# A change to a kernel

A Trainium2 kernel in raw Bass. Each change is traced through the code before it is run; then its result is given, and at the end why.

## The inputs

From the reference program:

~~~python
D_MODEL = 1024
BATCH = 1
SEQ = 2048
DEPTH = 2
EPS = 1e-6
GLA_HEADS = 4
GLA_DK = 64
GLA_DV = 128
GLA_GATE_RANK = 16
GLA_TAU = 16.0
GLA_CHUNK = 64
GLA_WIDTH = GLA_HEADS * GLA_DV
MLA_HEADS = 4
MLA_Q_RANK = 256
MLA_KV_RANK = 128
MLA_NOPE = 128
MLA_ROPE = 64
MLA_V = 128
MLA_QBLOCK = 128
MLA_WIDTH = MLA_HEADS * MLA_V
ROPE_THETA = 10000.0
SG_GROUPS = 8
SG_WIDTH = 2 * D_MODEL
SG_CHUNK = 128
N_EVEN = (DEPTH + 1) // 2
N_ODD = DEPTH // 2
EVEN_SPLITS = (GLA_HEADS * GLA_DK, GLA_HEADS * GLA_DK, GLA_WIDTH, GLA_GATE_RANK, GLA_GATE_RANK, GLA_WIDTH,
               MLA_Q_RANK, MLA_KV_RANK, MLA_ROPE, MLA_WIDTH)
EVEN_IN = sum(EVEN_SPLITS)
ODD_IN = 3 * SG_WIDTH
kernel_name = "hybrid_gla_mla_gmlp_encoder"
_drawn_inputs = setup_inputs
def setup_inputs(seed: int = 0) -> dict:
    key = jax.random.key(seed)
    ks = jax.random.split(key, 32)
    nrm = lambda k, shape, s: jax.random.normal(k, shape, jnp.float32) * s
    gain = lambda k, shape: 1.0 + nrm(k, shape, 0.02)
    D = D_MODEL
    x = nrm(ks[0], (BATCH, SEQ, D), 1.0)
    c = nrm(ks[1], (BATCH, D), 1.0)
    positions = jnp.arange(SEQ, dtype=jnp.int32)[None, :] + jax.random.randint(ks[2], (BATCH, 1), 0, 1024, jnp.int32)
    return {
        "x": x,
        "c": c,
        "positions": positions,
        "w_mod": nrm(ks[3], (DEPTH, D, 3 * D), 0.5 * D ** -0.5),
        "b_mod": nrm(ks[4], (DEPTH, 3 * D), 0.1),
        "g_pre": gain(ks[5], (DEPTH, D)),
        "g_post": gain(ks[6], (DEPTH, D)),
        "w_in_e": nrm(ks[7], (N_EVEN, D, EVEN_IN), D ** -0.5),
        "gla_w_gate_f": nrm(ks[8], (N_EVEN, GLA_GATE_RANK, GLA_HEADS * GLA_DK), GLA_GATE_RANK ** -0.5),
        "gla_b_gate_f": nrm(ks[9], (N_EVEN, GLA_HEADS * GLA_DK), 0.5),
        "gla_w_gate_b": nrm(ks[10], (N_EVEN, GLA_GATE_RANK, GLA_HEADS * GLA_DK), GLA_GATE_RANK ** -0.5),
        "gla_b_gate_b": nrm(ks[11], (N_EVEN, GLA_HEADS * GLA_DK), 0.5),
        "gla_g_norm": gain(ks[12], (N_EVEN, GLA_DV)),
        "mla_g_q": gain(ks[13], (N_EVEN, MLA_Q_RANK)),
        "mla_w_uq": nrm(ks[14], (N_EVEN, MLA_Q_RANK, MLA_HEADS * (MLA_NOPE + MLA_ROPE)), MLA_Q_RANK ** -0.5),
        "mla_g_kv": gain(ks[15], (N_EVEN, MLA_KV_RANK)),
        "mla_w_ukv": nrm(ks[16], (N_EVEN, MLA_KV_RANK, MLA_HEADS * (MLA_NOPE + MLA_V)), MLA_KV_RANK ** -0.5),
        "w_out_e": nrm(ks[17], (N_EVEN, GLA_WIDTH + MLA_WIDTH, D), (GLA_WIDTH + MLA_WIDTH) ** -0.5),
        "w_in_o": nrm(ks[18], (N_ODD, D, ODD_IN), D ** -0.5),
        "sg_g_norm": gain(ks[19], (N_ODD, SG_WIDTH)),
        "sg_b_norm": nrm(ks[20], (N_ODD, SG_WIDTH), 0.02),
        "sg_w_s": nrm(ks[21], (N_ODD, SG_GROUPS, SG_CHUNK, SG_CHUNK), SG_CHUNK ** -0.5),
        "sg_b_s": 1.0 + nrm(ks[22], (N_ODD, SG_GROUPS, SG_CHUNK), 0.1),
        "w_out_o": nrm(ks[23], (N_ODD, SG_WIDTH, D), SG_WIDTH ** -0.5),
    }
def setup_inputs(seed=0):
    import zlib
    import numpy as np
    out = dict(_drawn_inputs(seed))
    spreads = {}
    factors = {'g_pre': 3.381,
     'g_post': 6.079,
     'gla_g_norm': 8.0,
     'mla_g_q': 8.0,
     'mla_g_kv': 8.0,
     'sg_g_norm': 8.0,
     'sg_b_norm': 8.0,
     'sg_b_s': 2.708}
    for name, (base, spread) in spreads.items():
        noise = np.random.default_rng([zlib.crc32(name.encode()), seed]).standard_normal(out[name].shape)
        drawn = base * np.exp(spread * noise) if base else spread * noise
        out[name] = __import__('jax').numpy.asarray(drawn.astype(out[name].dtype))
    for name, factor in factors.items():
        out[name] = (out[name] * factor).astype(out[name].dtype)
    return out
~~~

## The kernel

This version passes the check below. Parts that the changes do not touch are left out, as marked.

~~~python
from contextlib import ExitStack
import numpy as np
import concourse.bass as bass
from concourse import mybir
F32 = mybir.dt.float32
F32R = mybir.dt.float32r
I32 = mybir.dt.int32
ALU = mybir.AluOpType
ACT = mybir.ActivationFunctionType
AX = mybir.AxisListType.X
ds = bass.ds
P = 128
D = 1024
S = 2048
KD = D // P
NT = S // P
NB = S // 512
EPS = 1e-6
TAU = 16.0
GH, DK, DV, RANK = 4, 64, 128, 16
MH, NOPE, ROPE, MV = 4, 128, 64, 128
# ... lines 22 to 31 left out
T_GA, T_GK, T_GQ, T_GV, T_CQ, T_CKV, T_GZ, T_MZ = 0, 1, 2, 5, 9, 11, 12, 16
O_RKR = 2 * RANK
N_TILES = 20
# ... lines 35 to 39 left out
def emit(nc, a, out):
    def scratch(name, shape):
        return nc.dram_tensor(name, shape, F32, kind="Internal").ap()
    projT = scratch("projT", (N_TILES, P, S))
    cumT = scratch("cumT", (4, P, S))
    mixT = scratch("mixT", (KD, P, S))
    q_all = scratch("q_all", (2, P, MH * S))
# ... lines 47 to 51 left out
    with ExitStack() as ctx:
        def sem(name):
            return ctx.enter_context(nc.semaphore(name))
        def at(name, off, shape, dt=F32):
            return nc.alloc_sbuf_tensor_at(name, shape, dt, offset=off)
        K = 1024
# ... lines 58 to 67 left out
        zero = at("zero", base + 1632 + 8 * K, [P, 8])
# ... lines 69 to 90 left out
        PS = ctx.enter_context(nc.psum_tensor("PS", [P, 8, 512], F32))
# ... lines 92 to 117 left out
        def mod_load(sp, n):
            half, k = n // KD, n % KD
# ... lines 120 to 124 left out
        def mod_sum(dve, n):
            half, k = n // KD, n % KD
# ... lines 127 to 155 left out
        def norm_load(sp, l, groups):
            src = a["x"] if l == 0 else x1
            for g in groups:
# ... lines 159 to 166 left out
                dst = xt[:, g % 2, :, :] if l == 0 else (xt4 if g == 4 else xt5)[:, :, :]
# ... lines 168 to 257 left out
        s_pev = sem("s_pev")
# ... lines 259 to 278 left out
        NBLK = 4 * N_TILES
# ... lines 280 to 386 left out
        NG = 8
# ... lines 388 to 481 left out
        s_las = [sem("s_las0"), sem("s_las1")]
# ... lines 483 to 586 left out
        vv = at("vv", X0 + 65 * K, [P, GH * DV])
        st = at("st", X0 + 67 * K, [P, 2, 2, DV])
# ... lines 589 to 595 left out
        s_bs = sem("s_bs")
# ... lines 597 to 615 left out
        def back_store_v(sp, n):
            sp.wait_ge(s_bv, n + 1)
            sp.dma_start(gla_vs[NT - 1 - n, :, 0:GH * DV], vv[:, :]).then_inc(s_bvs, 16)
# ... lines 619 to 624 left out
        def back_values(act, n):
# ... lines 626 to 629 left out
            act.activation(vv[:, :], PS[:, 7, :], ACT.Copy).then_inc(s_bv, 1)
        def back_start(dve):
            dve.wait_ge(s_gst, 32 * NG)
            dve.wait_ge(s_gtot, 2 * NG + 1)
            dve.memset(st[:, :, :, :], 0.0).then_inc(s_bs, 2)
# ... lines 635 to 643 left out
        def back_state(dve, n):
            dve.wait_ge(s_bc, n + 1)
            dve.wait_ge(s_bs, 2 + 2 * n)
            if n:
                dve.wait_ge(s_bss[(n + 1) % 2], 16 * ((n + 1) // 2))
            for p in range(2):
                dve.scalar_tensor_tensor(st[:, 1 - n % 2, p, :], st[:, n % 2, p, :], gtot[:, 2 + p, NT - 1 - n:NT - n],
                                         PS[:, 6, (2 + p) * DV:(3 + p) * DV], ALU.mult, ALU.add).then_inc(s_bs, 1)
        def back_turn(pe, n):
            pe.wait_ge(s_bk, n + 1)
            if n:
                pe.wait_ge(s_bkT, n)
                pe.wait_ge(s_bv, n)
                pe.wait_ge(s_bs, 2 + 2 * n)
            for p in range(2):
                pe.transpose(PS[:, 6, p * P:(p + 1) * P], kt[:, p, :], ident[:, :])
            for h in range(GH):
                mm = pe.transpose(PS[:, 7, h * P:(h + 1) * P], vt[:, h, :], ident[:, :])
            mm.then_inc(s_bt, 1)
        def back_contribution(pe, n):
            pe.wait_ge(s_bkT, n + 1)
            pe.wait_ge(s_bv, n + 1)
            if n:
                pe.wait_ge(s_bs, 2 + 2 * n)
            for h in range(GH):
                r = slice(DK * (h % 2), DK * (h % 2) + DK)
                mm = pe.matmul(PS[r, 6, (2 + h // 2) * DV:(3 + h // 2) * DV], kfT[:, h * DK:(h + 1) * DK],
                               vv[:, h * DV:(h + 1) * DV], start=True, stop=True)
            mm.then_inc(s_bc, 1)
        Y_BACK = NU - NT
        def proj_sp(sp):
# ... lines 675 to 686 left out
            level_kq(sp, 0, 0)
            level_fe(sp, 1, 0)
            for y in range(NU):
# ... lines 690 to 696 stand in the diff
                    lat_consts(sp)
                    pos_load(sp, 0)
                if y == NU - 1:
                    sp.wait_ge(s_pb, 8 + NBLK - 2)
# ... lines 701 to 703 left out
                if y == NU - 1:
# ... lines 705 to 707 left out
                    main_vs(sp, 1)
# ... lines 709 to 711 left out
                if y == 0:
                    for tp in ((0, 1), (1, 0)):
                        level_kq(sp, *tp)
# ... lines 715 to 724 stand in the diff
                if n >= 0 and n + 2 < NT:
                    back_decay(sp, n + 2)
                if 3 <= y < NU - 1:
# ... lines 728 to 733 left out
        def proj_act(act):
# ... lines 735 to 738 left out
            for y in range(NU):
# ... lines 740 to 744 left out
                        back_factors(act, n + 1)
                    back_values(act, n)
                if y == NU - 1:
# ... lines 748 to 753 stand in the diff
                if 2 <= y < NU - 1:
                    level_across(act, y - 2)
        def proj_dve(dve):
# ... lines 757 to 775 left out
        def proj_pool(pool):
# ... lines 777 to 780 left out
            pool.wait_ge(s_pb, 8 + NBLK - 2)
            for p in range(2):
                pool.memset(qf[p][:, :, :, :], 0.0).then_inc(s_gm, 1)
# ... lines 784 to 797 left out
        M0 = H0
        m_fe = [at("m_fe%d" % s, M0 + 8 * s * K, [P, 2, 2, P]) for s in range(4)]
        m_kq = [at("m_kq%d" % s, M0 + (8 * s + 2) * K, [P, 2, 2, P]) for s in range(4)]
        attT = [at("attT%d" % s, M0 + (8 * s + 4) * K, [P, GH, P]) for s in range(4)]
        m_z = [at("m_z%d" % s, M0 + o * K, [P, GH, P]) for s, o in enumerate((6, 14, 38, 53))]
        m_vs = [at("m_vs%d" % s, M0 + (32 + 8 * s) * K, [P, GH * DV + 2 * DV]) for s in range(4)]
        m_x = [at("m_x%d" % p, M0 + (35 + 8 * p) * K, [P, 3, 2, P]) for p in range(2)]
        osq = at("osq", M0 + 22 * K, [P, GH * P])
        orr = at("orr", M0 + 46 * K, [P, GH * P])
        m_kf = at("m_kf", M0 + 51 * K, [P, 2, 2, P])
        m_st = at("m_st", M0 + 30 * K, [P, 2, 2, DV])
        m_kT = [at("m_kT%d" % p, M0 + (55 + 8 * p) * K, [P, 2 * P]) for p in range(2)]
        og = at("og", M0 + 59 * K, [P, 2, GH, P])
        qf = [at("qf%d" % p, M0 + (64 + 8 * p) * K, [P, 2, GH, P]) for p in range(2)]
# ... lines 812 to 818 left out
        krs = at("krs", M0 + 95 * K, [P, S])
        krl = at("krl", M0 + 103 * K, [P, S], F32R)
        kr32 = at("kr32", M0 + 103 * K, [P, S])
# ... lines 822 to 832 left out
        cosb = at("cosb", M0 + 171 * K, [P, 2, 512])
        sinb = at("sinb", M0 + 175 * K, [P, 2, 512])
        turns = at("turns", M0 + 179 * K, [P, 512])
        mturn = at("mturn", M0 + 181 * K, [P, 512])
# ... lines 837 to 839 left out
        ang0 = at("ang0", M0 + 145 * K, [P, 512])
        turns0 = at("turns0", M0 + 147 * K, [P, 512])
        mturn0 = at("mturn0", M0 + 149 * K, [P, 512])
# ... lines 843 to 852 left out
        s_krl, E_krl = s_gst, 32 * NG
# ... lines 854 to 859 left out
        s_pss = sem("s_pss")
# ... lines 861 to 869 left out
        s_qn = [sem("s_qn0"), sem("s_qn1")]
        s_qr = [sem("s_qr0"), sem("s_qr1")]
# ... lines 872 to 875 left out
        s_mkt = sem("s_mkt")
        s_mkT = sem("s_mkT")
        s_mc = sem("s_mc")
# ... lines 879 to 886 left out
        s_mgz = sem("s_mgz")
        s_mst = [sem("s_mst0"), sem("s_mst1")]
        s_mzl, E_mzl = s_ll, 16 * NT
        s_mla, E_mla = s_lk, 16 * NT // 2
        s_wqr, E_wqr = s_bl[0], 32 * NT
        s_fold, E_fold = s_bl[1], 16 * NT
        def blk(tb):
            return slice(tb * 512, (tb + 1) * 512)
# ... lines 895 to 904 left out
        def lat_load(sp, tb):
            if tb >= 2:
                sp.wait_ge(s_pl[tb % 2], 32)
            sp.dma_start(cq32[:, :, blk(tb)], projT[T_CQ:T_CQ + 2, :, blk(tb)].rearrange("n p c -> p n c")).then_inc(s_pl[tb % 2], 16)
            sp.dma_start(ck32[:, blk(tb)], projT[T_CKV, :, blk(tb)]).then_inc(s_pl[tb % 2], 16)
        def pos_load(sp, tb):
            if tb:
                sp.wait_ge(s_ang, N_ANG * (tb - 1) + 1)
            sp.dma_start((posi if tb else pos0)[:, :], a["pos"][:, blk(tb)].broadcast_to([P, 512])).then_inc(s_pos, 16)
# ... lines 914 to 916 left out
            sp.dma_start(mcol[:, 5:6], a["gkv"]).then_inc(s_rot, 16)
        def lat_weights(sp):
# ... lines 919 to 929 stand in the diff
            sp.dma_start(q_all[0, :, n * S + tb * 512:n * S + (tb + 1) * 512], nst[:, n % 2, :]).then_inc(s_qn[n % 2], 16)
        def rope_store(sp, tb, r):
            sp.wait_ge(s_qd, 6 * tb + 3 * r + 3)
            for h in range(2):
                c = (2 * r + h) * S + tb * 512
                for half in range(2):
                    sp.dma_start(q_all[1, half * ROPE:(half + 1) * ROPE, c:c + 512], rst[h * ROPE:(h + 1) * ROPE, r, :]
                                 ).then_inc(s_qr[r], 16)
# ... lines 938 to 943 stand in the diff
                nope_store(sp, (t - 2) // 4, (t - 2) % 4)
            for r in range(2):
# ... lines 946 to 956 left out
        def lat_weights_act(act):
            act.wait_ge(s_rot, 48)
            act.wait_ge(s_wqr, E_wqr + 16)
            for k in range(2):
                act.activation(wqh[:, k, 512:], wq[:, k, :], ACT.Identity, bias=zero[:, 0:1], scale=mcol[:, 3 + k:4 + k]).then_inc(s_pwh, 1)
            for k in range(2):
                act.wait_ge(s_fold, E_fold + k + 1)
                act.activation(wqh[:, k, 0:512], PS[:, 3 + 2 * k, :], ACT.Identity, bias=zero[:, 0:1], scale=mcol[:, 3 + k:4 + k]
                               ).then_inc(s_pwh, 1)
        def lat_weights_dve(dve):
            dve.wait_ge(s_rot, 48)
            for k in range(2):
                dve.wait_ge(s_pwh, k + 1)
                dve.scalar_tensor_tensor(wql[:, k, 512:], wq[:, k, :], mcol[:, 3 + k:4 + k], wqh[:, k, 512:].bitcast(F32),
                                         ALU.mult, ALU.subtract).then_inc(s_pwl, 1)
            for k in range(2):
                dve.wait_ge(s_pwh, k + 3)
                dve.scalar_tensor_tensor(wql[:, k, 0:512], PS[:, 3 + 2 * k, :], mcol[:, 3 + k:4 + k], wqh[:, k, 0:512].bitcast(F32),
                                         ALU.mult, ALU.subtract).then_inc(s_pwl, 1)
        def lat_act(act, t):
            tb, ph = t // 4, t % 4
            if ph == 0 and 1 <= tb:
                act.wait_ge(s_krd, E_krd + 4 * (tb - 1) + 3)
                act.activation(krh[:, blk(tb - 1)], kr32[:, blk(tb - 1)], ACT.Copy).then_inc(s_ph, 1)
            if t == 0:
                lat_weights_act(act)
            if ph == 0 and tb < NB:
                act.wait_ge(s_pl[tb % 2], 32 * (tb // 2 + 1))
                if tb:
                    act.wait_ge(s_pss, tb)
                act.activation(sqq[:, :, :], cq32[:, :, blk(tb)], ACT.Square).then_inc(s_psq, 1)
                act.activation(sqk[:, :], ck32[:, blk(tb)], ACT.Square).then_inc(s_psq, 1)
                act.activation(cqh[:, :, blk(tb)], cq32[:, :, blk(tb)], ACT.Copy).then_inc(s_ph, 1)
            if tb < NB and ph == (1 if tb else 2):
# ... lines 991 to 994 left out
                ang = cosb[:, tb % 2, :] if tb else ang0[:, :]
                act.activation(sinb[:, tb % 2, :], ang, ACT.Sin, scale=mcol[:, 1:2]).then_inc(s_sin, 1)
                act.activation(absb[:, :], ang, ACT.Abs).then_inc(s_sin, 1)
                act.wait_ge(s_sin, E_sin + 3 * tb + 2)
                act.activation(cosb[:, tb % 2, :], absb[:, :], ACT.Sin, bias=mcol[:, 2:3], scale=-1.0).then_inc(s_sin, 1)
            if ph == 3 and tb < NB:
                act.wait_ge(s_pn, tb + 1)
                act.activation(ckh[:, blk(tb)], ck32[:, blk(tb)], ACT.Copy).then_inc(s_ph, 1)
            if t == 5:
                act.wait_ge(s_pkv, E_pkv + 16)
                act.activation(wvh[:, :], wv[:, :], ACT.Copy).then_inc(s_pwh, 1)
        def lat_evict(act, t):
            if 2 <= t:
# ... lines 1008 to 1010 left out
                if m >= 2:
                    act.wait_ge(s_qn[m % 2], 16 * (m // 2))
                act.activation(nst[:, m % 2, :], PS[:, l_bank(n), :], ACT.Copy).then_inc(s_qa, 1)
        def lat_dve(dve, t):
# ... lines 1015 to 1017 left out
            if ph == 0 and 1 <= tb:
                b = blk(tb - 1)
                dve.wait_ge(s_ph, 3 * tb)
                dve.tensor_tensor(krl[:, b], kr32[:, b], krh[:, b].bitcast(F32), ALU.subtract).then_inc(s_krd, 1)
            if ph == 0 and tb < NB:
                b = blk(tb)
                dve.wait_ge(s_ph, 3 * tb + 1)
                dve.wait_ge(s_psq, 2 * tb + 2)
                dve.tensor_tensor(cql[:, :, b], cq32[:, :, b], cqh[:, :, b].bitcast(F32), ALU.subtract).then_inc(s_plo, 1)
            if ph == 1 and tb < NB:
                r = slice(4 * tb, 4 * tb + 4)
                dve.wait_ge(s_pss, tb + 1)
                dve.tensor_scalar(rq2[:, 0, r], PS[:, l_bank(0), 0:4], 1.0 / QR / SM_SCALE ** 2, EPS / SM_SCALE ** 2, ALU.mult,
                                  ALU.add).then_inc(s_pr, 1)
                dve.tensor_scalar(rq2[:, 1, r], PS[:, l_bank(0), 4:8], 1.0 / KVR, EPS, ALU.mult, ALU.add).then_inc(s_pr, 1)
            if ph == 2 and tb < NB:
                dve.wait_ge(s_prb, tb + 1)
                dve.scalar_tensor_tensor(ck32[:, blk(tb)], ck32[:, blk(tb)], mcol[:, 5:6], PS[:, l_bank(2), :], ALU.mult, ALU.mult
# ... lines 1036 to 1043 stand in the diff
                dve.wait_ge(s_krd, E_krd + 4 * tb + 2)
                dve.tensor_tensor(kr32[:, b], kr32[:, b], krs[:, b], ALU.add).then_inc(s_krd, 1)
                dve.wait_ge(s_ph, 3 * tb + 2)
                dve.tensor_tensor(ckl[:, b], ck32[:, b], ckh[:, b].bitcast(F32), ALU.subtract).then_inc(s_plo, 1)
            if t == 6:
                dve.wait_ge(s_pwh, 5)
                dve.tensor_tensor(wvl[:, :], wv[:, :], wvh[:, :].bitcast(F32), ALU.subtract).then_inc(s_pwl, 1)
            if 1 <= t <= NT:
                tb, ph = lat_phase(t)
                r = ph - 3
                if r >= 0:
# ... lines 1055 to 1062 left out
                    dve.tensor_tensor(rst[:, r, :], rst[:, r, :], rsw[:, r, :], ALU.add).then_inc(s_qd, 1)
                if 0 <= r + 1 < 2:
                    r, n = r + 1, ROT_USE[r + 1]
                    dve.wait_ge(s_qp, 8 * tb + Q_ORD[n] + 1)
                    if tb:
                        dve.wait_ge(s_qr[r], 64 * tb)
                    dve.wait_ge(s_sin, E_sin + 3 * tb + 3)
                    dve.tensor_tensor(rst[:, r, :], PS[:, l_bank(n), :], cosb[:, tb % 2, :], ALU.mult).then_inc(s_qd, 1)
        def lat_angle(pool, tb, k):
            magic = float(np.float32(1.5 * 2 ** 23))
            c1 = 6.28125
# ... lines 1074 to 1080 stand in the diff
                    pool.wait_ge(s_qd, 6 * (tb - 1))
                    pool.wait_ge(s_krd, E_krd + 4 * (tb - 2) + 2)
                pool.tensor_copy(ang, (posi if tb else pos0)[:, :]).then_inc(s_ang, 1)
                return
            pool.wait_ge(s_ang, N_ANG * tb + k)
            if k == 1:
                pool.wait_ge(s_rot, 48)
                pool.tensor_tensor(ang, ang, mcol[:, 0:1].broadcast_to([P, 512]), ALU.mult).then_inc(s_ang, 1)
            elif k == 2:
                pool.tensor_scalar(turn[:, :], ang, float(1 / (2 * np.pi)), magic, ALU.mult, ALU.add).then_inc(s_ang, 1)
            elif k == 3:
                pool.tensor_scalar(turn[:, :], turn[:, :], -magic, None, ALU.add).then_inc(s_ang, 1)
            elif k == N_ANG - 1:
                pool.tensor_scalar(ang, ang, lim, -lim, ALU.min, ALU.max).then_inc(s_ang, 1)
            elif k % 2 == 0:
                pool.tensor_scalar(mturned[:, :], turn[:, :], -(c1, c2, c3)[k // 2 - 2], None, ALU.mult).then_inc(s_ang, 1)
            else:
                pool.tensor_tensor(ang, ang, mturned[:, :], ALU.add).then_inc(s_ang, 1)
        def lat_pool(pool, t):
            if t >= 2:
                tb, part = (t + 2) // 4, (t + 2) % 4
                if tb < NB and part < 3:
                    for k in range(4 * part, min(4 * part + 4, N_ANG)):
                        lat_angle(pool, tb, k)
            if t % 4 == 1 and t // 4 < NB:
# ... lines 1106 to 1109 left out
        def lat_pe(pe, t, part):
# ... lines 1111 to 1113 left out
            for n in LAT_USES[ph][part]:
# ... lines 1115 to 1125 left out
                if n == 0:
# ... lines 1127 to 1132 left out
                    mm.then_inc(s_pss, 1)
# ... lines 1134 to 1139 left out
                else:
# ... lines 1141 to 1145 left out
                    for k in range(2):
                        pe.matmul(bank, wqh[:, k, c], cqh[:, k, blk(tb)], start=(k == 0), stop=False)
                        pe.matmul(bank, wqh[:, k, c], cql[:, k, blk(tb)], start=False, stop=False)
                        mm = pe.matmul(bank, wql[:, k, c], cqh[:, k, blk(tb)], start=False, stop=(k == 1))
# ... lines 1150 to 1154 left out
        def main_fk(sp, t):
# ... lines 1156 to 1158 left out
            sp.dma_start(m_kq[s].rearrange("p h w c -> p (h w) c"), projT[T_GK:T_GK + 4, :, tok].rearrange("n p c -> p n c")
                         ).then_inc(s_ml[s], 16)
        def main_att(sp, t):
            for u in range(2):
                sp.wait_ge(s_las[u], 16 * (t + 1))
            sp.dma_start(attT[t % 4][:, :, :], gla_a[t, :, :, :]).then_inc(s_mla[t % 4], 16)
        def main_vs(sp, t):
            sp.wait_ge(s_bvs, 16 * (NT - t))
            sp.wait_ge(s_bss[(NT - 1 - t) % 2], 16 * ((NT - 1 - t) // 2 + 1))
            sp.dma_start(m_vs[t % 4][:, :], gla_vs[t, :, :]).then_inc(s_mla[t % 4], 16)
# ... lines 1169 to 1180 left out
        def main_sp(sp):
            def load(t):
                if t >= 4:
                    sp.wait_ge(s_mo, t - 3)
                    sp.wait_ge(s_mc, t - 3)
                main_fk(sp, t)
                main_vs(sp, t)
                main_att(sp, t)
            def load_z(t):
                if t >= 4:
                    sp.wait_ge(s_mgz, t - 3)
                sp.dma_start(m_z[t % 4][:, :, :], projT[T_GZ:T_GZ + 4, :, t * P:(t + 1) * P].rearrange("h p c -> p h c")
                             ).then_inc(s_mzl[t % 4], 16)
            def store(t):
                sp.wait_ge(s_mgz, t + 1)
                sp.dma_start(mixT[0:GH, :, t * P:(t + 1) * P].rearrange("h p c -> p h c"), og[:, t % 2, :, :]
                             ).then_inc(s_mst[t % 2], 16)
            lat_load(sp, 0)
            level_store(sp, NU - 2)
            for j in (NBLK - 2, NBLK - 1):
                stored(sp, j)
# ... lines 1202 to 1217 stand in the diff
                if t >= 2:
                    store(t - 2)
# ... lines 1220 to 1231 stand in the diff
                    act.wait_ge(s_mss, t)
                act.activation(osq[:, :], PS[:, o_bank(t), :], ACT.Square).then_inc(s_mos, 1)
            def rstd(t):
                act.wait_ge(s_mrb, t + 1)
                if t:
# ... lines 1237 to 1244 stand in the diff
                lat_evict(act, t)
                if t >= 2:
                    rstd(t - 2)
# ... lines 1248 to 1252 left out
        def main_dve(dve):
            dve.wait_ge(s_pb, 8 + NBLK)
# ... lines 1255 to 1257 left out
            def q_states(t):
# ... lines 1259 to 1262 left out
                for e in range(2):
                    r = slice(DK * e, DK * e + DK)
                    dve.tensor_tensor(qf[t % 2][r, :, e:GH:2, :],
                                      m_kq[s][r, :, 1].unsqueeze(1).broadcast_to([DK, 2, 2, P]),
                                      m_x[t % 2][r, 0:2], ALU.mult).then_inc(s_mqf, 1)
            def state(t):
                dve.wait_ge(s_mc, t + 1)
# ... lines 1270 to 1272 left out
                for p in range(2):
                    dve.scalar_tensor_tensor(m_st[:, 1 - t % 2, p, :], m_st[:, t % 2, p, :], gtot[:, p, t:t + 1],
                                             PS[:, 7, p * DV:(p + 1) * DV], ALU.mult, ALU.add).then_inc(s_ms, 1)
            def mean(t):
# ... lines 1277 to 1279 left out
                dve.tensor_scalar(ocol[:, t % 2, :], PS[:, n_bank(t), 0:GH], 1.0 / (DK * DV), EPS, ALU.mult, ALU.add
                                  ).then_inc(s_mrr, 1)
            def normed(t):
                dve.wait_ge(s_mor, t + 1)
                if t >= 2:
                    dve.wait_ge(s_mst[t % 2], 16 * (t // 2))
# ... lines 1286 to 1300 left out
        def main_pool(pool):
            def k_state(t):
                pool.wait_ge(s_msx, t * 5 + 5)
                if t >= 2:
                    pool.wait_ge(s_mkt, t - 1)
                pool.tensor_tensor(m_kf[:, t % 2, :, :], m_kq[t % 4][:, :, 0], m_x[t % 2][:, 2, :, :], ALU.mult).then_inc(s_mkf, 1)
            def rstd(t):
                pool.wait_ge(s_mrr, 2 * t + 1)
                pool.tensor_tensor(ocol[:, t % 2, :], ocol[:, t % 2, :], negh[:, 0:GH], ALU.pow).then_inc(s_mrr, 1)
# ... lines 1310 to 1314 left out
            for t in range(NT + 2):
                if 1 <= t <= NT:
                    rstd(t - 1)
                if t + 1 < NT:
                    k_state(t + 1)
# ... lines 1320 to 1328 stand in the diff
                    pe.wait_ge(s_mkT, t)
                for p in range(2):
                    mm = pe.transpose(PS[:, 6, p * P:(p + 1) * P], m_kf[:, t % 2, p, :], ident[:, :])
                mm.then_inc(s_mkt, 1)
            def contribution(t):
                pe.wait_ge(s_mkT, t + 1)
# ... lines 1335 to 1360 stand in the diff
                if t >= 2:
                    pe.wait_ge(s_mor, t - 1)
# ... lines 1363 to 1365 left out
                for h in range(GH):
                    mm = pe.matmul(PS[:, n_bank(t), h:h + 1], osq[:, h * P:(h + 1) * P], ones[:, 0:1], start=True, stop=True)
                mm.then_inc(s_mss, 1)
            def spread(t):
                pe.wait_ge(s_mrr, 2 * t + 2)
                for h in range(GH):
                    mm = pe.matmul(PS[:, n_bank(t), h * P:(h + 1) * P], ocol[:, t % 2, h:h + 1].broadcast_to([P, P]), ident[:, :],
                                   start=True, stop=True)
                mm.then_inc(s_mrb, 1)
            turn(0)
            level_pe(pe, NU - 1)
            for t in range(NT + 1):
# ... lines 1378 to 1386 left out
                if t + 1 < NT:
                    turn(t + 1)
# ... lines 1389 to 1391 left out
        mvh = at("mvh", M0, [P, MH, S], F32R)
        mvl = at("mvl", M0 + 32 * K, [P, MH, S], F32R)
# ... lines 1394 to 1401 stand in the diff
        mx4 = at("mx4", M0 + 171 * K, [P, 2, 4])
        rs4 = at("rs4", M0 + 171 * K + 32, [P, 2, 4])
# ... lines 1404 to 1411 left out
        s_kh = sem("s_kh")
        s_kl = sem("s_kl")
# ... lines 1414 to 1420 left out
        def piece_act(act, n):
            act.wait_ge(s_kp, n + 1)
            act.activation(mvh[:, :, n * P:(n + 1) * P], PS[:, 6 + n % 2, :].rearrange("p (h c) -> p h c", h=MH), ACT.Copy
                           ).then_inc(s_kh, 1)
        def piece_dve(dve, n):
            dve.wait_ge(s_kh, n + 1)
            dve.tensor_tensor(mvl[:, :, n * P:(n + 1) * P], PS[:, 6 + n % 2, :].rearrange("p (h c) -> p h c", h=MH),
                              mvh[:, :, n * P:(n + 1) * P].bitcast(F32), ALU.subtract).then_inc(s_kl, 1)
        s_qi = [sem("s_qi0"), sem("s_qi1")]
        s_q = sem("s_q")
        s_S = sem("s_S")
# ... lines 1432 to 1444 left out
        NP_ = NT // 2
# ... lines 1446 to 1450 left out
        def mod1_start(pool):
            for u in range(2):
                pool.wait_ge(s_qn[u], 32 * NB)
                pool.wait_ge(s_qr[u], 64 * NB)
            pool.wait_ge(s_sin, E_sin + 3 * NB)
# ... lines 1456 to 1465 left out
        def mod1_sum(dve, h, i, u):
# ... lines 1467 to 1471 left out
            dve.scalar_tensor_tensor(acc, mw1[:, u, :], cvec[:, ds(i, 1)], acc, ALU.mult, ALU.add).then_inc(s_macc, 1)
        def mod1_pe(pe):
            pe.wait_ge(s_macc, 2 * KD + MH * NT)
            for half in range(2):
                mod_cols(pe, macc1, half)
            for bank, src in ((1, macc1[:, 2 * D:2 * D + 512]), (2, macc1[:, 2 * D + 512:]), (3, maccg[:, 0:512]), (4, maccg[:, 512:])):
                mm = pe.matmul(PS[:, bank, :], ones[:, :], src, start=True, stop=True)
# ... lines 1479 to 1484 left out
        def attn_pe(pe):
            def scores(h, N, u, banks):
                pe.wait_ge(s_q, N * 3 + 9)
                for b in banks:
# ... lines 1489 to 1494 left out
                    pe.matmul(o, qsl[:, u, 2, :], krl[:, c], start=False, stop=True).then_inc(s_S, 1)
            def turn(N, u, c):
# ... lines 1497 to 1519 left out
            def step(h, i):
                I = i + h * NP_
# ... lines 1522 to 1524 left out
                for u in range(2):
                    N = i * 2 + (h * NT + u)
# ... lines 1527 to 1578 left out
        def attn_act(act):
# ... lines 1580 to 1590 left out
            def step(h, i):
                I = i + h * NP_
                opening = h == 0 and isinstance(i, int) and i == 0
                for u in range(2):
                    N = i * 2 + (h * NT + u)
# ... lines 1596 to 1633 left out
        def attn_dve(dve):
# ... lines 1635 to 1643 left out
            def sums(N, u):
                dve.wait_ge(s_exp, N * 4 + 8)
                dve.wait_ge(s_dg, N + 1)
                dve.tensor_reduce(rsm[:, u:u + 1], rs4[:, u, :], AX, ALU.add).then_inc(s_rinv, 1)
                dve.wait_ge(s_rinv, N * 2 + 1)
                dve.reciprocal(rinv[:, u:u + 1], rsm[:, u:u + 1]).then_inc(s_rinv, 1)
            def los(N, u, c):
                dve.wait_ge(s_hi, N * 4 + c + 1)
                o = slice(4 * c, 4 * c + 4), slice(u * P, (u + 1) * P)
                dve.tensor_tensor(ptl[:, o[0], o[1]], PS[:, 4 + c % 2, :].rearrange("p (k q) -> p k q", k=4),
                                  pth[:, o[0], o[1]].bitcast(F32), ALU.subtract).then_inc(s_lo, 1)
            def shared(I):
                dve.wait_ge(s_rb, I + 2)
                dve.wait_ge(s_mlg, I * 16 + 16)
                dve.tensor_tensor(mzt[:, :], PS[:, 7, 0:2 * P], mzt[:, :], ALU.mult).then_inc(s_rz, 1)
            def outs(I):
                dve.wait_ge(s_rz, I + 2)
                dve.wait_ge(s_O, I * 4 + 8)
                dve.wait_ge(s_ast, I * 16 + 16)
                dve.tensor_tensor(ost[:, :], PS[:, 6, 0:2 * P], mzt[:, :], ALU.mult).then_inc(s_oe, 1)
            def step(h, i):
                I = i + h * NP_
                opening = h == 0 and isinstance(i, int) and i == 0
                for u in range(2):
                    N = i * 2 + (h * NT + u)
# ... lines 1669 to 1687 left out
                    else:
                        pieces(10, 11)
                        maximum(N, i, u, 3)
                        if not opening:
                            shared(I - 1)
                        pieces(12)
                        lo(2)
                        if not opening:
                            outs(I - 1)
# ... lines 1697 to 1701 left out
            heads(dve, step)
            for c in range(4):
                los(MH * NT - 1, 1, c)
# ... lines 1705 to 1728 stand in the diff
                    diagonal(I * 2 + u, I, u)
                    split(I * 2 + 2 + u, I + 1, u)
            for u in range(2):
                diagonal(MH * NT - 2 + u, MH * NP_ - 1, u)
        def attn_sp(sp):
            for u in range(2):
                sp.wait_ge(s_qn[u], 32 * NB)
                sp.wait_ge(s_qr[u], 64 * NB)
            def query(N, u):
                sp.wait_ge(s_q, N * 3 + 3)
                sp.dma_start(qraw[:, u, :, :], q_all[:, :, ds(N * P, P)].rearrange("w p q -> p w q")).then_inc(s_qi[u], 16)
            def gates(h, i, I):
                sp.wait_ge(s_oe, I + 1)
                sp.dma_start(mzt[:, :], projT[h + T_MZ, :, ds(i * (2 * P), 2 * P)]
                             ).then_inc(s_mlg, 16)
            def store(h, i, I):
                sp.wait_ge(s_oe, I + 2)
                sp.dma_start(mixT[h + GH, :, ds(i * (2 * P), 2 * P)], ost[:, :]
                             ).then_inc(s_ast, 16)
            def step(h, i, last):
                I = i + h * NP_
                for u in range(2):
                    if not last:
                        query(I * 2 + 2 + u, u)
                    mod1_load(sp, h, i, u)
                if not isinstance(i, int) or i:
                    store(h, i - 1, I - 1)
# ... lines 1756 to 1763 stand in the diff
                with sp.Fori(1, NP_ - (h == MH - 1)) as i:
                    step(h, i, False)
            step(MH - 1, NP_ - 1, True)
# ... lines 1767 to 1807 left out
        def out_sp(sp, l, out, between=None, before=None, after=None):
# ... lines 1809 to 1859 left out
        def out_act(act, l, between=None, after=None):
# ... lines 1861 to 1868 left out
            def split(t, i, u):
                act.wait_ge(s_of[u], (6 * l + i - 1) * 16)
                if isinstance(t, int) and t < O_G + 2:
                    if t == O_G + 1:
                        act.wait_ge(s_ok, o_c(l, OK[l]))
                else:
                    act.wait_ge(s_om, NT * l + t - 1)
                act.activation(o["fh"][:, u, :, :], o["f"][:, u % OF[l], :, :], ACT.Copy).then_inc(s_ofh, 1)
# ... lines 1877 to 1899 left out
        def out_pool(pool, l, between=None):
# ... lines 1901 to 1906 left out
            def split(t, i, u):
                pool.wait_ge(s_ofh, o_f(l, t) + 1)
                pool.tensor_tensor(o["fl"][:, u, :, :], o["f"][:, u % OF[l], :, :], o["fh"][:, u, :, :].bitcast(F32),
                                   ALU.subtract).then_inc(s_ofl, 1)
# ... lines 1911 to 2225 left out
        def uz_dve(dve):
# ... lines 2227 to 2231 left out
            with dve.Fori(0, CT // 2) as grp:
                for half in range(2):
# ... lines 2234 to 2252 left out
                    for tb in range(NB):
# ... lines 2254 to 2257 left out
        def uz_pe(pe):
# ... lines 2259 to 2263 left out
            with pe.Fori(0, CT // 2) as grp:
                for half in range(2):
                    c = grp * 2 + half
                    pe.wait_ge(s_wlo, c * 2 + N_TILES + 3)
                    for tb in range(NB):
# ... lines 2269 to 2279 left out
                    for tb in range(NB):
# ... lines 2281 to 2284 left out
        def _(sp):
# ... lines 2286 to 2288 left out
            sp.sem_inc(s_ast, 16)
            last_store = attn_sp(sp)
            for j in range(4):
                sp.sem_inc(s_vst[j], 1)
            out_sp(sp, 0, x1, lambda j: norm_load(sp, 1, (4 + j,)), last_store, lambda: v_load(sp, 0))
            v_sp(sp)
            sp.sem_inc(s_ust, 1)
# ... lines 2296 to 2300 left out
        def _(pool):
            const_pool(pool)
            pool.sem_inc(s_wlo, 2)
# ... lines 2304 to 2311 stand in the diff
            for g in (6, 7):
                norm_pool_front(pool, g)
            uz_pool(pool)
            out_pool(pool, 1)
        @block.scalar
        def _(act):
# ... lines 2318 to 2321 left out
            act.sem_inc(s_exp, 4)
            attn_act(act)
            act.sem_inc(s_vev, 2)
            out_act(act, 0, lambda: (norm_act_front(act, 4), norm_act_front(act, 5)), lambda: v_act_split(act, 0))
            v_act(act)
            act.sem_inc(s_uz, 4)
# ... lines 2328 to 2330 left out
        def _(dve):
# ... lines 2332 to 2334 left out
            dve.sem_inc(s_lo, 2)
            dve.sem_inc(s_oe, 1)
            dve.sem_inc(s_rz, 1)
            attn_dve(dve)
            dve.sem_inc(s_umu, 1)
            dve.sem_inc(s_oz, 4)
            dve.sem_inc(s_vbn, 4)
            out_dve(dve, 0, lambda: (norm_dve_scale(dve, 4), norm_dve_scale(dve, 5)), lambda: v_dve_split(dve, 0))
            v_dve(dve)
            dve.sem_inc(s_umz, 2)
# ... lines 2345 to 2347 left out
        def _(pe):
            pe.sem_inc(s_pb, 8)
# ... lines 2350 to 2352 left out
            pe.sem_inc(s_S, 8)
            pe.sem_inc(s_T, 8)
            pe.sem_inc(s_O, 4)
            pe.sem_inc(s_rb, 1)
            attn_pe(pe)
            pe.sem_inc(s_vk, 8)
# ... lines 2359 to 2419 left out
~~~

## The check

Each version is built for the chip and then run in the instruction-level simulator with its race detector on. The run must end, and the outputs must be finite and agree with the reference within bounds. A version can fail by a data race, a semaphore race, a deadlock, NaN or inf, wrong values, a read of memory that it has not written, or a refusal by the build. The simulator fills memory that was never written with NaN and refuses most reads of bytes that still belong to an earlier tile.

## Change 1, to the kernel above

~~~diff
--- before.py
+++ after.py
@@ -690,7 +690,7 @@
                 j, n = 16 + 2 * y, y - Y_BACK
                 if y and y % 2 == 0 and j // 4 + 2 < N_TILES:
                     proj_load(sp, j // 4 + 2)
-                if n >= 0:
+                if 0 <= n < NT - 1:
                     back_store_s(sp, n)
                 if y == NU - 3:
                     sp.wait_ge(s_wlo, N_TILES)
@@ -715,10 +715,10 @@
                 if n >= 0:
                     if n + 1 < NT:
                         back_load(sp, n + 1)
-                    back_store_v(sp, n)
+                    if n < NT - 1:
+                        back_store_v(sp, n)
                 if y == NU - 1:
                     level_store(sp, y - 2)
-                    main_vs(sp, 0)
                     sp.wait_ge(s_pb, 8 + NBLK)
                     lat_weights(sp)
                 proj_store(sp, j + 1)
@@ -748,6 +748,7 @@
                     level_across(act, y - 2)
                     for t in range(2):
                         main_factors(act, t)
+                    main_turned(act, 0)
                 proj_evict(act, j + 1)
                 if n == -1:
                     back_factors(act, 0)
@@ -919,11 +920,11 @@
             sp.dma_start(wqn[:, :, :], a["wqn"]).then_inc(s_pw, 16)
             sp.dma_start(wkn[:, :, :], a["wkn"]).then_inc(s_pw, 16)
             sp.dma_start(wq[:, :, :], a["wq"]).then_inc(s_wqr, 16)
-        def rope_keys(sp):
-            for dst, r in ((kr32, 0), (krs, 1)):
-                for half in range(4):
-                    src = O_RKR + ROPE // 2 * ((half + r) % 2)
-                    sp.dma_start(dst[half * 32:half * 32 + 32, :], projT[T_GA, src:src + 32, :]).then_inc(s_krl, 16)
+        def rope_keys(sp, tb):
+            if tb:
+                sp.wait_ge(s_krl, E_krl + 80 * tb)
+            for dst, to, src, n in ((kr32, 0, 0, 64), (kr32, 64, 0, 64), (krs, 0, 32, 32), (krs, 32, 0, 64), (krs, 96, 0, 32)):
+                sp.dma_start(dst[to:to + n, blk(tb)], projT[T_GA, O_RKR + src:O_RKR + src + n, blk(tb)]).then_inc(s_krl, 16)
         def nope_store(sp, tb, n):
             m = 4 * tb + n
             sp.wait_ge(s_qa, m + 1)
@@ -938,6 +939,8 @@
         def lat_sp(sp, t):
             if t in POS_AT:
                 pos_load(sp, POS_AT[t])
+            if t % 4 == 1 and 0 < t // 4 < NB:
+                rope_keys(sp, t // 4)
             if t in (2, 6):
                 lat_load(sp, 2 + t // 4)
             if 2 <= t <= NT + 1:
@@ -1036,8 +1039,7 @@
                                          ).then_inc(s_pn, 1)
             if ph == 3 and tb < NB:
                 b = blk(tb)
-                if tb == 0:
-                    dve.wait_ge(s_krl, E_krl + 128)
+                dve.wait_ge(s_krl, E_krl + 80 * (tb + 1))
                 dve.wait_ge(s_sin, E_sin + 3 * tb + 3)
                 dve.tensor_tensor(kr32[:, b], kr32[:, b], cosb[:, tb % 2, :], ALU.mult).then_inc(s_krd, 1)
                 dve.tensor_tensor(krs[:, b], krs[:, b], sinb[:, tb % 2, :], ALU.mult).then_inc(s_krd, 1)
@@ -1074,7 +1076,8 @@
             c2 = float(np.float32(np.round((2 * np.pi - c1) * 2 ** 20) / 2 ** 20))
             c3 = float(np.float32(2 * np.pi - c1 - c2))
             lim = float(np.nextafter(np.float32(np.pi), np.float32(0)))
-            ang, turn, mturned = (cosb[:, tb % 2, :], turns, mturn) if tb else (ang0[:, :], turns0, mturn0)
+            ang = cosb[:, tb % 2, :] if tb else ang0[:, :]
+            turn, mturned = (turns, mturn) if tb >= 2 else (turns0, mturn0)
             if k == 0:
                 pool.wait_ge(s_pos, E_pos + 16 * (tb + 1))
                 if tb >= 2:
@@ -1202,16 +1205,16 @@
             load_z(0)
             load(2)
             level_store(sp, NU - 1)
+            pos_load(sp, 1)
             load_z(1)
-            for u in range(2):
-                sp.wait_ge(s_las[u], 16 * NT)
-            pos_load(sp, 1)
-            rope_keys(sp)
+            rope_keys(sp, 0)
             load(3)
             load_z(2)
             load_z(3)
             lat_load(sp, 1)
             sp.dma_start(wv[:, :], a["wvl"].rearrange("p h c -> p (h c)")).then_inc(s_pkv, 16)
+            for u in range(2):
+                sp.wait_ge(s_las[u], 16 * NT)
             for t in range(NT + 2):
                 if t + 4 < NT:
                     load(t + 4)
@@ -1220,12 +1223,21 @@
                     if t + 2 < NT:
                         load_z(t + 2)
                 lat_sp(sp, t)
+                if t == NT - 2:
+                    first_queries(sp)
+        def first_queries(sp):
+            sp.wait_ge(s_pss, NB)
+            for u in range(2):
+                sp.wait_ge(s_qn[u], 32)
+                sp.wait_ge(s_qr[u], 64)
+            for u in range(2):
+                sp.dma_start(qraw[:, u, :, :], q_all[:, :, u * P:(u + 1) * P].rearrange("w p q -> p w q")).then_inc(s_qi[u], 16)
+        def main_turned(act, t):
+            act.wait_ge(s_mkt, t + 1)
+            if t >= 2:
+                act.wait_ge(s_mc, t - 1)
+            act.activation(m_kT[t % 2][:, :], PS[:, 6, 0:2 * P], ACT.Copy).then_inc(s_mkT, 1)
         def main_act(act):
-            def turned(t):
-                act.wait_ge(s_mkt, t + 1)
-                if t >= 2:
-                    act.wait_ge(s_mc, t - 1)
-                act.activation(m_kT[t % 2][:, :], PS[:, 6, 0:2 * P], ACT.Copy).then_inc(s_mkT, 1)
             def squares(t):
                 act.wait_ge(s_mo, t + 1)
                 if t:
@@ -1237,8 +1249,8 @@
                     act.wait_ge(s_mog, t)
                 act.activation(orr[:, :], PS[:, n_bank(t), :], ACT.Copy).then_inc(s_mor, 1)
             for t in range(NT + 2):
-                if t < NT:
-                    turned(t)
+                if 0 < t < NT:
+                    main_turned(act, t)
                 if t == 0:
                     for y in range(NU - 2, NU):
                         level_across(act, y)
@@ -1320,9 +1332,13 @@
                 if t >= 2:
                     gated(t - 2)
                 lat_pool(pool, t)
+                if t == NT - 1:
+                    for u in range(2):
+                        query_split(pool, u, 0, u, False)
         def main_pe(pe):
             pe.wait_ge(s_bkT, NT)
             pe.wait_ge(s_bv, NT)
+            pe.sem_inc(s_mla[0], 16)
             def turn(t):
                 pe.wait_ge(s_mkf, t + 1)
                 if t:
@@ -1335,26 +1351,30 @@
                 pe.wait_ge(s_mla[t % 4], E_mla + 32 * (t // 4 + 1))
                 if t:
                     pe.wait_ge(s_ms, 2 * t)
+                vals = m_vs[t % 4] if t else vv
                 for h in range(GH):
                     r = slice(DK * (h % 2), DK * (h % 2) + DK)
                     mm = pe.matmul(PS[r, 7, h // 2 * DV:(h // 2 + 1) * DV], m_kT[t % 2][:, h * DK:(h + 1) * DK],
-                                   m_vs[t % 4][:, h * DV:(h + 1) * DV], start=True, stop=True)
+                                   vals[:, h * DV:(h + 1) * DV], start=True, stop=True)
                 mm.then_inc(s_mc, 1)
             def outputs(t):
                 s = t % 4
                 pe.wait_ge(s_mqf, 2 * t + 2)
                 if t:
                     pe.wait_ge(s_ms, 2 * t)
-                else:
+                if t < 2:
                     pe.wait_ge(s_gm, 8)
-                    pe.wait_ge(s_pev, NBLK)
+                    pe.wait_ge(s_pev, NBLK - 1 + t)
+                    pe.wait_ge(s_bs, 2 * NT)
                 if t >= 2:
                     pe.wait_ge(s_mog, t - 1)
+                vals = m_vs[s] if t else vv
                 for h in range(GH):
                     o = PS[:, o_bank(t), h * P:(h + 1) * P]
-                    pe.matmul(o, m_vs[s][:, h * DV:(h + 1) * DV], attT[s][:, h, :], start=True, stop=False)
+                    back = m_vs[s][:, (GH + h // 2) * DV:(GH + 1 + h // 2) * DV] if t else st[:, (NT - 1) % 2, h // 2, :]
+                    pe.matmul(o, vals[:, h * DV:(h + 1) * DV], attT[s][:, h, :], start=True, stop=False)
                     pe.matmul(o, m_st[:, t % 2, h // 2, :], qf[t % 2][:, 0, h, :], start=False, stop=False)
-                    mm = pe.matmul(o, m_vs[s][:, (GH + h // 2) * DV:(GH + 1 + h // 2) * DV], qf[t % 2][:, 1, h, :], start=False, stop=True)
+                    mm = pe.matmul(o, back, qf[t % 2][:, 1, h, :], start=False, stop=True)
                 mm.then_inc(s_mo, 1)
             def sums(t):
                 pe.wait_ge(s_mos, t + 1)
@@ -1394,8 +1414,8 @@
         pb_ = at("pb_", M0 + 111 * K, [P, 2, S])
         pth = at("pth", M0 + 127 * K, [P, NT, 2 * P], F32R)
         ptl = at("ptl", M0 + 143 * K, [P, NT, 2 * P], F32R)
-        qraw = at("qraw", M0 + 163 * K, [P, 2, 2, P])
-        qsl = at("qsl", M0 + 165 * K, [P, 2, 3, P], F32R)
+        qraw = at("qraw", M0 + 68 * K, [P, 2, 2, P])
+        qsl = at("qsl", M0 + 76 * K, [P, 2, 3, P], F32R)
         diag = at("diag", M0 + 168 * K, [P, 2, P])
         mzt = at("mzt", M0 + 169 * K, [P, 2 * P])
         ost = at("ost", M0 + 170 * K, [P, 2 * P])
@@ -1705,24 +1725,25 @@
             shared(MH * NP_ - 1)
             outs(MH * NP_ - 1)
             mod1_end(dve)
+        def query_split(pool, N, I, u, used=True):
+            pool.wait_ge(s_qi[u], I * 16 + 16)
+            if used:
+                pool.wait_ge(s_S, N * 4 + 4)
+            pool.tensor_tensor(qsl[:, u, 0:3:2, :], qraw[:, u, :, :],
+                               zero[:, 0:1].unsqueeze(1).broadcast_to([P, 2, P]), ALU.add).then_inc(s_q, 1)
+            pool.wait_ge(s_q, N * 3 + 7)
+            pool.tensor_tensor(qsl[:, u, 1, :], qraw[:, u, 0, :], qsl[:, u, 0, :].bitcast(F32), ALU.subtract).then_inc(s_q, 1)
+            pool.wait_ge(s_q, N * 3 + 8)
+            pool.tensor_tensor(qsl[ROPE:P, u, 2, :], qraw[ROPE:P, u, 1, :], qsl[ROPE:P, u, 2, :].bitcast(F32), ALU.subtract
+                               ).then_inc(s_q, 1)
+            pool.wait_ge(s_q, N * 3 + 9)
         def attn_pool(pool):
             def split(N, I, u):
-                pool.wait_ge(s_qi[u], I * 16 + 16)
-                pool.wait_ge(s_S, N * 4 + 4)
-                pool.tensor_tensor(qsl[:, u, 0:3:2, :], qraw[:, u, :, :],
-                                   zero[:, 0:1].unsqueeze(1).broadcast_to([P, 2, P]), ALU.add).then_inc(s_q, 1)
-                pool.wait_ge(s_q, N * 3 + 7)
-                pool.tensor_tensor(qsl[:, u, 1, :], qraw[:, u, 0, :], qsl[:, u, 0, :].bitcast(F32), ALU.subtract).then_inc(s_q, 1)
-                pool.wait_ge(s_q, N * 3 + 8)
-                pool.tensor_tensor(qsl[ROPE:P, u, 2, :], qraw[ROPE:P, u, 1, :], qsl[ROPE:P, u, 2, :].bitcast(F32), ALU.subtract
-                                   ).then_inc(s_q, 1)
-                pool.wait_ge(s_q, N * 3 + 9)
+                query_split(pool, N, I, u)
             def diagonal(N, I, u):
                 pool.wait_ge(s_rinv, N * 2 + 2)
                 pool.wait_ge(s_rb, I + 1)
                 pool.tensor_tensor(diag[:, u, :], ident[:, :], rinv[:, u:u + 1].broadcast_to([P, P]), ALU.mult).then_inc(s_dg, 1)
-            split(0, 0, 0)
-            split(1, 0, 1)
             mod1_start(pool)
             with pool.Fori(0, MH * NP_ - 1) as I:
                 for u in range(2):
@@ -1756,8 +1777,6 @@
                 elif h:
                     store(h - 1, NP_ - 1, I - 1)
                 gates(h, i, I)
-            for u in range(2):
-                query(u, u)
             mod1_rows(sp)
             for h in range(MH):
                 step(h, 0, False)
@@ -2304,8 +2323,8 @@
             pool.wait_ge(s_set, 4)
             start_pool(pool)
             proj_pool(pool)
+            pool.sem_inc(s_q, 6)
             main_pool(pool)
-            pool.sem_inc(s_q, 6)
             pool.sem_inc(s_dg, 2)
             attn_pool(pool)
             out_pool(pool, 0, lambda: (norm_pool_front(pool, 4), norm_pool_front(pool, 5)))
~~~

### Trace

1. Hunks in order.
- proj_sp: `back_store_s` and `back_store_v` are skipped for n = 15, and `main_vs(sp, 0)` is gone. Touches gla_vs[0], s_bvs, s_bss, s_mla[0].
- proj_act: `main_turned(act, 0)` sits before `proj_evict(act, j + 1)`. Touches bank 6, m_kT[0], s_mkt, s_mkT.
- rope_keys goes per 512-column block, with five DMAs. lat_sp issues blocks 1 to 3 and lat_dve waits 80 per block.
- lat_angle: block 1 now uses turns0/mturn0.
- main_sp: pos_load(1) is earlier, and the s_las wait comes after lat_load(1) and wv. first_queries is new at t = 14.
- main_act: turned(0) leaves the loop. main_pool: query_split runs at t = 15.
- main_pe: 16 is added to s_mla[0], and t = 0 reads vv and st. The s_pev wait is split and s_bs is waited.
- qraw moves to M0+68K and qsl to M0+76K. Their old first fills in attn_sp/attn_pool go, and `sem_inc(s_q, 6)` precedes main_pool.

2. Back store counts. s_bvs now ends at 15*16 = 240. main_vs(1) wants 16*15 = 240 and s_bss[0] >= 16*(14//2+1) = 128. Even n from 0 to 14 give 8 stores, 128. main_vs(2) wants s_bss[1] >= 112, and odd n from 1 to 13 give 7*16 = 112. back_state(14) waits s_bss[1] >= 112 and a trip n = 15 would wait s_bss[0] >= 128, both reachable. No printed wait needs the sixteenth store. Aliases of s_bvs or s_bss in left-out lines cannot be checked.

3. Are vv and st the right data for t = 0? back_values(15) writes vv for token block 0, and main_pe waits `s_bv, NT`, so the last value is in. The layout matches: gla_vs columns 0:512 come from vv. back_state(n) reads index n%2 and writes 1-n%2, so the state entering n = 15 is st[:,1], equal to `(NT - 1) % 2`. It is written at n = 14. s_bs is 2 after the memset and 2+2*15 = 32 after n = 14, equal to `2 * NT`. A trip n = 15 would write index 0 only. Operands are [128,128] SBUF slices, legal for both matmul sides.

4. Who might overwrite vv (X0+65K, 2 KiB) or st (X0+67K, 2 KiB) before outputs(0)? X0 relative to M0 is left out. The diff moves block 1 off turns/mturn (M0+179K to 183K, 4 KiB). The first use of turns is then tb = 2, whose k = 0 is at Pool t = 6 and waits `s_qd, 6 * (tb - 1)` = 6. Those six rotary steps consume PE products from block 0. lat_pe for that block runs in the loop after PE has passed t = 0, and matmuls complete in program order. That closes the turns case.

5. turns0/mturn0 for tb = 1: all users are Pool instructions, separated by `s_ang, N_ANG * tb + k`, so block 0 is finished. What else holds M0+147K to 151K during Pool t = 2 to 4 is in left-out lines. Nothing printed writes there then.

6. s_mla[0]. contribution(0) waits E_mla+32. The increments are main_att(0) with 16 and the PE with 16, so both are required. Load(4), the next user, waits `s_mo, t - 3` = 1 and s_mc = 1, after the wait was passed. Could the PE increment feed an older s_lk wait? PE stands after all projection work there and only level_pe(31) remains. With four semaphores of eight loads each, unit 31 would be on another entry, though the mapping is left out. At t = 4 the value E+64 is reached normally.

7. Does main_turned(0) deadlock Act? It needs s_mkt = 1 from turn(0), which needs s_mkf = 1, s_bkT = 16 and s_bv = 16. back_values(15) and main_factors precede it on Act, and k_state(0) needs s_msx = 5 from main_factors. The only Act work pushed behind it is evict(79). PE must issue block 79 first, which needs an older eviction; evict(77) was in y = 30. Nothing printed on the path to turn(0) waits s_pev = 80, and Pool's lines before k_state(0) are left out. The m_kT[0] write at M0+55K follows the transposes, hence block 79's reads of the H region.

8. outputs(0) waits s_pev >= 79, so block 78 is evicted while 79 may still be read. The Trainium skill says two engines in one bank and quadrant collide, so o_bank(0) must not be block 79's bank. outputs(1) waits 80. That is the shape of a two-bank alternation, but the mappings are left out. The PE sums and squares of later steps wait s_mos and s_psq, which Act gives after evict(79) in its FIFO.

9. rope_keys mapping. Old krs quarters take source 32, 0, 32, 0. New: [0:32] from 32, [32:96] from 0..63, [96:128] from 0, the same. kr32 gets the 64 rows twice, the same. Count: 5*16 = 80; DVE waits E+80, E+160, E+320 at the last. Can two blocks mix on the semaphore? `sp.wait_ge(s_krl, E_krl + 80 * tb)` stands before each later block, so no. For tb = 1, SP issues at t = 5 after load(9) with s_mo >= 6, while DVE needs it at t = 7, so no cycle. The in-place krl write touches only block tb-1.

10. SP without its earlier s_las wait. load(3) still has main_att's own wait, 64. pos_load(1) waits s_ang >= 1, from Pool's block 0 start. The last level DMA stores may be in flight while posi, cq32 block 1 and wv are filled. Whether those share bytes with the level staging is left out. rope_keys writes M0+95K to 111K.

11. first_queries reads head 0, columns 0 to 255. That needs nope store m = 0 and rope r = 0, block 0. `s_qn[u], 32` is clean because Act holds m = 4 and 5 until 32. s_qr[0] = 64 is all four DMAs, and DVE reuses rst only after 64*tb. DRAM data is complete.

12. Destinations: qraw is 2048 bytes, M0+68K to 70K, and qsl 3072 bytes, 76K to 79K. qf[0] ends at 68K and qf[1] spans 72K to 76K, so neither is touched. m_kT[1] ends at 64K. A resident of the gaps such as the square buffers would be freed by `s_pss, NB`. Angle work of block 3 (Act t = 13) is ordered too: SP's store(12) at t = 14 needs s_mgz, which needs Act's rstd(12) in trip 14. mvh/mvl end at M0+64K. Some of the other attention buffers are left out.

13. s_q: 6 is added before main_pool, then the split of N = 0 gives 7, 8, 9 and N = 1 gives 10, 11, 12, matching its waits. query(2) wants 9 and scores(0) wants 9. s_qi = 16 is supplied by first_queries before the Pool wait. SP trip 14 needs gated(12), which Pool did in trip 14, so there is no cycle. Dropping the s_S wait is right, as no scores precede.

14. Weighing: every count, index and value that is printed agrees. The riskiest new access is PE's read of vv and st at t = 0, closed by `s_bv, NT` and `s_bs, 2 * NT`. Residual risk is an unseen overlap, first around the moved s_las wait or the new qraw/qsl place, which would be a data race. The forecast is a pass.

Verdict before the run: it passes the check (chance of passing: 73 in 100).

### Result

The version failed with a data race.

~~~text
RaceCondition: Single-core race (core 0)
WRITE(mvl_167) without proper synchronization with prior op READ(og_127) that updates s_mst0 to 128, but this WRITE only waited on s_mst0 >= 112. The prior op is SDMA packets on HWDGE queue of SP (qSPDynamicHW) engines 0,1,2,3,4,5,6,7,8,9,10,11,12,13,14,15 (#525 on engine 0).
Prior Instruction I-1293 :  SP DMACopy wait:S[s_mgz]>=15 out=[dt.float32@mixT_set+1792:[[2048, 128], [262144, 4], [1, 128]]] in=[dt.float32@og_127_set:[[1024, 128], [128, 4], [1, 128]]] queue=qSPDynamicHW mode=Copy oob_is_err=True cce_op=AluOpType.bypass single_packet=False ant_dge_precooked=True  update:S[s_mst0]+=16
Current Instruction I-7491 : DVE TensorTensor wait:S[s_kh]>=7 out=[dt.float32r@mvl_167_set+768:[[8192, 128], [2048, 4], [1, 128]]] in=[dt.float32@PS_set+3072:[[4096, 128], [1, 512]], dt.float32@mvh_166_set+768:[[8192, 128], [2048, 4], [1, 128]]] op=AluOpType.subtract  update:S[s_kl]++1
~~~

## Trying a fix

The message sets the read of `og` by the SP store of `og[:, 0]` that brings `s_mst0` to 128 against the DVE subtract into `mvl` with `s_kh` >= 7. The eighth even store is `store(14)`. The write is `piece_dve` with n = 6: head 3 starts at M0+56K, so pieces 6 to 9 cover `og[:, 0]`, and 10 to 13 cover `og[:, 1]`. DVE's last wait, in `normed(14)`, counts 112. Before the change `query(0, 0)` was issued behind every store; its ring writes followed their reads, and scores waited for it through `s_q`. `first_queries` at t = 14 comes before stores 13 to 15, and before the last nope and rope stores. A repair must supply the completions of the last `og` stores. `piece_dve` is where `og` is first overwritten, so 128 is due there on both semaphores; attention's PE start regains the `s_qn` and `s_qr` waits.

~~~diff
--- before.py
+++ after.py
@@ -1445,4 +1445,7 @@
         def piece_dve(dve, n):
             dve.wait_ge(s_kh, n + 1)
+            if n == 6:
+                for u in range(2):
+                    dve.wait_ge(s_mst[u], 16 * (NT // 2))
             dve.tensor_tensor(mvl[:, :, n * P:(n + 1) * P], PS[:, 6 + n % 2, :].rearrange("p (h c) -> p h c", h=MH),
                               mvh[:, :, n * P:(n + 1) * P].bitcast(F32), ALU.subtract).then_inc(s_kl, 1)
@@ -1504,4 +1507,7 @@
                 dve.tensor_tensor(g, PS[:, bank, :], g, ALU.mult).then_inc(s_mod, 1)
         def attn_pe(pe):
+            for u in range(2):
+                pe.wait_ge(s_qn[u], 32 * NB)
+                pe.wait_ge(s_qr[u], 64 * NB)
             def scores(h, N, u, banks):
                 pe.wait_ge(s_q, N * 3 + 9)
~~~

Eight stores per parity bring each `s_mst` to 128, so both halves of `og` have been read before piece 6, and the Pool gating behind those stores, with its reads of `m_z`, is ordered as well. The counts are met by earlier SP, Act and Pool work, so no cycle arises. The remaining risks are a later reuse of `s_mst` in a left-out line, and another buffer overlap that the late queries used to order. A pass is more likely than not. Chance of passing: 77 in 100.

The patched version passed the check.

The run confirms that the `s_mst` waits and the PE waits together clear the race; the patched version was not run on a chip. The `s_mst` waits cure the fault. The `s_qn` and `s_qr` waits add order that no run tested alone: they hold the first scores behind the last nope and rope stores, and the need for them rests on left-out buffer places. That `gated` reads `m_z` is likewise a guess at left-out lines.

## Why change 1 failed

An engine may overwrite a buffer that an SP DMA reads only after a wait that covers that read. The DMA page of the Trainium skill gives the completion semaphore as the ordering a kernel has. Before the change the cover reached DVE through PE work that followed the first scores' wait on `s_q`; which PE increment carried it, the one behind `s_kp` and `s_kh` or another, rests on left-out lines. On a chip the pair is equally unordered: a late store read could send `mvl` bytes to `mixT`; how often was not run.

The trace in hindsight. Step 12 wrote "mvh/mvl end at M0+64K" and used it only to show that `qraw` and `qsl` lie clear. It never asked what lay beneath `mvl`, although `og = at("og", M0 + 59 * K, ...)` is printed. Step 13 checked the counts and the supply of the moved loads, but did not ask which earlier DMAs their old place on SP's queue had fenced.

The printed code showed it: `store(t - 2)` puts the last stores in trips 16 and 17, `first_queries` runs at `t == NT - 2`, and `piece_dve` waited only for `s_kh`. Step 14 called PE's read of `vv` and `st` the riskiest new access and placed the residual risk first at the s_las wait or the new `qraw`/`qsl` bytes, all the wrong place, though it named a data race as the kind. The counts in steps 2, 9, 11 and 13 hold on recount.

To carry over. When a DMA whose completion other engines wait for moves earlier on its queue, list the DMAs it used to follow, and for each find another wait before any engine overwrites their SBUF source, under its own name or an aliasing one.
